# A change to a kernel

A Trainium2 kernel in raw Bass. Each change is traced through the code before it is run; then its result is given, and at the end why.

## The inputs

From the reference program:

~~~python
D_MODEL = 1024
BATCH = 1
SEQ = 1024
DEPTH = 1
EXPAND = 2
D_INNER = EXPAND * D_MODEL
D_CONV = D_INNER // 2
D_RET = D_INNER - D_CONV
RET_HEADS = 4
RET_QK_DIM = 256
RET_V_DIM = D_RET // RET_HEADS
CONV_WIDTH = 31
CHUNK = 128
ROPE_BASE = 10000.0
NORM_EPS = 1e-6
N_IN = 3 * D_CONV + 2 * RET_HEADS * RET_QK_DIM + 2 * D_RET
_first_inputs = first_inputs
_narrow_inputs = first_inputs
CHUNK_2 = 64
D_MIX = D_MODEL
HEAD_DIM = 64
GROUP_W = D_MIX // 4
A_GROUPS = GROUP_W // HEAD_DIM
A_BLOCK = 128
B_HEADS = GROUP_W // HEAD_DIM
B_PREV_CHUNKS = 8
B_BAND = (B_PREV_CHUNKS + 1) * CHUNK_2
REL_CLIP = 128
C_HEADS = GROUP_W // HEAD_DIM
IDX_HEADS = 8
IDX_DIM = 64
TOPK_MAX = 256
Q_BLOCK = 128
T5_BUCKETS = 32
T5_MAX_DIST = 128
N_MEM = 256
M_HEADS = GROUP_W // HEAD_DIM
DEEPNORM_ALPHA = (2 * DEPTH) ** 0.25
DEEPNORM_BETA = (8 * DEPTH) ** -0.25
LN_EPS = 1e-5
D_IN = sum(SPLITS)
_first_inputs_2 = second_inputs
_narrow_inputs_2 = second_inputs
CHUNK_3 = 64
D_FF = 2816
def setup_inputs(seed=0):
    out = dict(first_inputs(seed))
    for name, value in second_inputs(seed + 1).items():
        if name != "x":
            out[name + "_2"] = value
    for name, value in third_inputs(seed + 2).items():
        if name != "x":
            out[name + "_3"] = value
    return out
def setup_inputs(seed=0):
    import zlib
    import numpy as np
    out = dict(_drawn_inputs(seed))
    spreads = {}
    factors = {}
    for name, (base, spread) in spreads.items():
        noise = np.random.default_rng([zlib.crc32(name.encode()), seed]).standard_normal(out[name].shape)
        drawn = base * np.exp(spread * noise) if base else spread * noise
        out[name] = __import__('jax').numpy.asarray(drawn.astype(out[name].dtype))
    for name, factor in factors.items():
        out[name] = (out[name] * factor).astype(out[name].dtype)
    return out
~~~

## The kernel

This version passes the check below. Parts that the changes do not touch are left out, as marked.

~~~python
from contextlib import ExitStack
import numpy as np
import concourse.bass as bass
from concourse import mybir
F32 = mybir.dt.float32
F32R = mybir.dt.float32r
I32 = mybir.dt.int32
ACT = mybir.ActivationFunctionType
ALU = mybir.AluOpType
AXX = mybir.AxisListType.X
P = 128
S = 1024
D = 1024
KT = D // P
# ... lines 15 to 19 left out
RET_DK = 256
# ... lines 21 to 44 left out
        self.eng, self.sem, self.n = eng, sem, 0
# ... lines 46 to 56 left out
def build(nc, a, out):
    top = ExitStack()
    held = []
    def sem(name):
        held.append(nc.alloc_semaphore(name))
        return held[-1]
# ... lines 63 to 66 left out
    def at(kb, name, shape, dt=F32):
        size = 4 * int(np.prod(shape[1:]))
        assert kb * 1024 + size <= 206 * 1024, (name, kb, size)
        return nc.alloc_sbuf_tensor_at(name, shape, dt, offset=17 * 1024 + int(kb * 1024))
    with top:
# ... lines 72 to 79 left out
        pair = [top.enter_context(nc.psum_tensor(f"pair{i}", [P, 2, HALF], F32)) for i in range(4)]
        def col(name, i=None, n=1):
            at, count = COL[name]
            return cols[:, at:at + count] if i is None else cols[:, at + i:at + i + n]
        def flat(pr):
            return pr[:, :, :].rearrange("p a b -> p (a b)")
# ... lines 86 to 143 left out
        def open_scalar(act):
# ... lines 145 to 147 left out
            def deviation(half):
# ... lines 149 to 151 left out
                nc.scalar.activation(rstd[:, 4 * half:4 * half + 4], ss[:, 4 * half:4 * half + 4], ACT.Sqrt, bias=eps6[:],
                                     scale=1.0 / D).then_inc(std_done, 1)
            def modulated(k):
                j, i = divmod(k, 2)
                act.wait_ge(g1_ok, j + 1)
                for to, done in ((u_hi[:, k, :], u_hi_ok), (xT[:, k, :], u_raw_ok)):
                    nc.scalar.activation(to, xT[:, k, :], ACT.Identity, bias=msum[:, j, i:i + 1],
                                         scale=g1[:, k:k + 1]).then_inc(done, 1)
# ... lines 160 to 163 left out
            nc.scalar.activation(cact[:], col("c"), ACT.Silu).then_inc(cact_ok, 1)
# ... lines 165 to 168 left out
            for t in range(TT):
                act.wait_ge(xt_mm, t + 1)
                nc.scalar.activation(xT[:, :, t * P:(t + 1) * P],
                                     flat(pair[XT_PAIR[t % 3]]).rearrange("p (k s) -> p k s", s=P),
                                     ACT.Copy).then_inc(xt_ok, 1)
# ... lines 174 to 363 left out
        def high_part(act, n):
# ... lines 365 to 367 left out
            nc.scalar.activation(slot_view(w_parts[0], n), slot_view(wt, n), ACT.Copy).then_inc(job_hi, 1)
# ... lines 369 to 381 left out
        with nc.Block() as block:
            @block.sync
            def _(sp):
                open_sync(sp)
            @block.tensor
            def _(pe):
                open_tensor(pe)
            @block.scalar
            def _(act):
                open_scalar(act)
            @block.vector
            def _(dve):
# ... lines 394 to 466 left out
        def first_scalar(act):
# ... lines 468 to 473 left out
            for n in range(N_JOBS):
# ... lines 475 to 478 left out
                if n < GLU:
                    act.wait_ge(job_mm, n + 1)
                    if n % 2 == 0:
# ... lines 482 to 484 left out
                        nc.scalar.activation(sig[:], flat(pair_of(n)), ACT.Sigmoid).then_inc(sig_ok, 1)
                elif n < V0:
# ... lines 487 to 493 left out
                    nc.scalar.activation(qk_st[:, 2 * (i % 2) + s, :], flat(pair_of(n)), ACT.Copy,
                                         scale=1.0 if i < KT // 2 else RET_DK ** -0.5).then_inc(evac, 1)
                elif n < G0:
                    m = n - V0
                    if m % KT == KT - 1:
                        for t in range(TT):
                            act.wait_ge(v_mm, m // KT * TT + t + 1)
                            nc.scalar.activation(v[:, t, m // KT * HALF:(m // KT + 1) * HALF],
                                                 pair[t // 2][:, t % 2, :], ACT.Copy).then_inc(evac, 1)
                else:
# ... lines 504 to 509 left out
                    nc.scalar.activation(qk_st[:, m % 2, :], flat(pair_of(n)), ACT.Silu).then_inc(evac, 1)
# ... lines 511 to 519 left out
                if n == G0 + 9:
                    act.wait_ge(sq_mm, 1)
                    nc.scalar.activation(inv[:], flat(pair[3]), ACT.Sqrt, bias=eps6[:]).then_inc(std_ok, 1)
                if n in (G0 + 10, G0 + 11):
                    for k in range((n - G0 - 10) * 4, (n - G0 - 9) * 4):
                        act.wait_ge(scaled_ok, k + 1)
                        nc.scalar.activation(cT[:, k, :], cT[:, k, :], ACT.Silu, bias=col("conv_ln_b", k),
                                             scale=col("conv_ln_g", k)).then_inc(act_ok, 1)
        def first_vector(dve):
# ... lines 529 to 552 left out
            def center():
                dve.wait_ge(mu_mm, 1)
                for k in range(KT):
                    nc.vector.tensor_tensor(cT[:, k, :], cT[:, k, :], flat(pair[2]), ALU.subtract).then_inc(cent_ok, 1)
# ... lines 557 to 566 left out
            def scale():
# ... lines 568 to 596 left out
            for n in range(N_JOBS):
                if 1 <= n < N_JOBS - 2:
                    low_part(dve, n + 2)
                if n < GLU and n % 2:
# ... lines 601 to 603 left out
                    nc.vector.tensor_tensor(aT[:, i, PAD:], flat(pair_of(n)), sig[:], ALU.mult).then_inc(evac, 1)
# ... lines 605 to 781 left out
        def ret_scalar(act):
# ... lines 783 to 789 left out
            def decays(c):
                act.wait_ge(kt_mm, c + 1)
                for h in range(HEADS):
                    nc.scalar.activation(kd[:, h, :], pair[0][:, h // 2, h % 2 * RET_DK:(h % 2 + 1) * RET_DK],
                                         ACT.Copy, scale=dec[:, HEADS + h:HEADS + h + 1]).then_inc(kd_ok, 1)
            def point_high(j):
# ... lines 796 to 798 left out
                nc.scalar.activation(whole(pw_parts[0], j % 2), whole(wt, j % 2), ACT.Copy).then_inc(pw_hi, 1)
            decays(0)
            act.wait_ge(act_ok, KT)
            for c in range(TT):
# ... lines 803 to 810 left out
                if 1 <= c <= 4:
                    for k in (2 * c - 2, 2 * c - 1):
                        nc.scalar.activation(c_hi[:, k, :], cT[:, k, :], ACT.Copy).then_inc(c_hi_ok, 1)
# ... lines 814 to 819 left out
        def ret_vector(dve):
# ... lines 821 to 870 left out
            for j in range(KT):
# ... lines 872 to 875 left out
                nc.vector.tensor_tensor(ycT[:, j, :], flat(pw_pair[j % 2]), cgate[:, j % 2, :],
# ... lines 877 to 885 left out
        def project_out(tag, lhs, w_tile, w_order, w_loads, res_src, xt, tmp, small, g_bc, b_bc, g_src, b_src, dst,
# ... lines 887 to 911 left out
            def run_sync(sp):
                for i, (to, src, _) in enumerate(w_loads):
# ... lines 914 to 927 left out
            def run_tensor(pe, tail=()):
# ... lines 929 to 946 left out
                for n, k in enumerate(w_order):
# ... lines 948 to 960 left out
                for t in range(2, TT):
                    pe.wait_ge(res_ok, t - 1)
                    for h in range(2):
                        for n, k in enumerate(w_order):
# ... lines 965 to 980 left out
            def evacuate(act, t):
                act.wait_ge(tr_mm, t + 1)
                nc.scalar.activation((hT[0] if parts else hT)[:, :, t * P:(t + 1) * P],
                                     flat(pair[2]).rearrange("p (k s) -> p k s", s=P), ACT.Copy).then_inc(tr_ok, 1)
                if t >= raw_from:
                    nc.scalar.activation(raw[:, :, t * P:(t + 1) * P],
                                         flat(pair[2]).rearrange("p (k s) -> p k s", s=P), ACT.Copy).then_inc(raw_ok, 1)
            def run_scalar(act, ahead=None, at_tile=None):
                if split:
                    for j in range(len(late)):
# ... lines 991 to 993 left out
                        high, _, source = part(j)
                        nc.scalar.activation(high, source, ACT.Copy).then_inc(part_hi, 1)
# ... lines 996 to 1003 left out
                for t in range(TT):
                    if first_norm:
# ... lines 1006 to 1008 left out
                        nc.scalar.activation(sd, sq_, ACT.Sqrt, bias=eps6[:], scale=1.0 / D).then_inc(norm_sd, 1)
                    act.wait_ge(norm_in, t + 1)
                    nc.scalar.activation(sd, mv_[:, 1:2], ACT.Sqrt, bias=eps5[:]).then_inc(norm_sd, 1)
                    if t and hT is not None:
                        evacuate(act, t - 1)
                    if at_tile:
                        at_tile(act, t)
                if hT is not None:
                    evacuate(act, TT - 1)
            def run_vector(dve):
# ... lines 1019 to 1025 left out
                def low_part(t):
                    dve.wait_ge(tr_ok, t + 1)
                    nc.vector.tensor_tensor(hT[1][:, :, t * P:(t + 1) * P],
                                            flat(pair[2]).rearrange("p (k s) -> p k s", s=P),
                                            hT[0][:, :, t * P:(t + 1) * P].bitcast(F32),
                                            ALU.subtract).then_inc(lo_ok, 1)
                for t in range(TT):
                    x_ = xt[:, t % ring, :]
                    y_ = flat(pair[t % 2])
# ... lines 1035 to 1063 left out
        def first_parts(pool, early, own, raw_w, w_parts, raw_x, x_parts, x_ready):
            chain = Count(pool, own)
            ones = ones_col[:].broadcast_to([P, D])
            for i, (raw, (high, low)) in enumerate(zip(raw_w + [raw_x], w_parts + [x_parts])):
                if i in (0, len(raw_w)):
                    pool.wait_ge(*(x_ready if i else early))
                chain.then(nc.gpsimd.tensor_tensor(high, raw, ones[:, 0:raw.shape[1]], ALU.mult))
                nc.gpsimd.tensor_tensor(low, raw, high.bitcast(F32), ALU.subtract)
# ... lines 1072 to 1076 left out
        xo = [at(kb, f"xo{i}", [P, D]) for i, kb in enumerate((169, 173, 177))]
# ... lines 1078 to 1085 left out
        ch_hi, ch_lo, ch_mm, ch_out, h2_lo_ok = (sem(x) for x in ("ch_hi", "ch_lo", "ch_mm", "ch_out", "h2_lo_ok"))
# ... lines 1087 to 1163 left out
        def tr_bank(t, b):
            return pair[1][:, b, :] if t < TT - 1 else pair[CH_PAIR[1 + b]][:, 1, :]
        def out_tensor(pe):
# ... lines 1167 to 1174 left out
            for n in range(N_STEPS):
# ... lines 1176 to 1183 left out
                for j, t in enumerate(O_GROUPS[g]):
# ... lines 1185 to 1210 left out
            bank, w_hi, w_lo = pair[CH_PAIR[0]][:, 1, :], ch_hi_of(0), ch_part_lo[0]
# ... lines 1212 to 1217 left out
            last.then_inc(ch_mm, 1)
            for n in range(1, 3):
                channel(pe, n, 1)
        def out_scalar(act):
            at_high = [0]
            def highs(upto):
                for n in range(at_high[0], min(upto, N_SPLITS)):
# ... lines 1225 to 1232 left out
                    nc.scalar.activation(wo_parts[0][:, n % 2, :], wo_raw[:, n % 2, :], ACT.Copy).then_inc(wo_hi_ok, 1)
                    if n < NK:
                        nc.scalar.activation(x_parts(k)[0][:, k % KT, :], (ycT if k < KT else yrT)[:, k % KT, :],
                                             ACT.Copy).then_inc(x_hi_ok, 1)
                at_high[0] = max(at_high[0], min(upto, N_SPLITS))
            def evacuate(t):
                act.wait_ge(tr_mm, t + 1)
                if t < TT - 1:
                    nc.scalar.activation(h2_parts[0][:, :, t * P:(t + 1) * P],
                                         flat(pair[1]).rearrange("p (k s) -> p k s", s=P), ACT.Copy).then_inc(tr_ok, 1)
                    return
                for b in range(2):
                    last = nc.scalar.activation(h2_parts[0][:, 4 * b:4 * b + 4, t * P:(t + 1) * P],
                                                tr_bank(t, b).rearrange("p (k s) -> p k s", s=P), ACT.Copy)
                last.then_inc(tr_ok, 1)
            act.wait_ge(gated, TT)
            for g, tokens in enumerate(O_GROUPS):
# ... lines 1250 to 1254 left out
                for j, t in enumerate(tokens):
# ... lines 1256 to 1263 left out
                nc.scalar.activation(sd1, ssq, ACT.Sqrt, bias=eps6[:], scale=1.0 / D).then_inc(rms_ok, 1)
# ... lines 1265 to 1269 left out
                for j, t in enumerate(tokens):
                    highs(at0 + 12 + j)
                    evacuate(t)
# ... lines 1273 to 1275 left out
        def out_vector(dve):
            def add(j, t):
# ... lines 1278 to 1281 left out
                nc.vector.tensor_tensor(tmp1[:], flat(bank_of[j]), gate_bc[:], ALU.mult).then_inc(gate_ok, 1)
# ... lines 1283 to 1300 left out
            def low_part(t):
                dve.wait_ge(tr_ok, t + 1)
                if t < TT - 1:
                    nc.vector.tensor_tensor(h2_parts[1][:, :, t * P:(t + 1) * P],
                                            flat(pair[1]).rearrange("p (k s) -> p k s", s=P),
# ... lines 1306 to 1317 left out
            for g, tokens in enumerate(O_GROUPS):
                at0 = NEW * (g + 1)
                if g:
                    for j, t in enumerate(O_GROUPS[g - 1]):
# ... lines 1322 to 1326 left out
                for j, t in enumerate(tokens[1:]):
# ... lines 1328 to 1334 left out
                for j, t in enumerate(tokens):
                    normalize(j, t)
                    out_lows(dve, at0 + 4 + j)
                for j, t in enumerate(tokens):
# ... lines 1339 to 1344 left out
                for j, t in enumerate(tokens):
# ... lines 1346 to 1358 left out
        top_f = at(15.625, "top_f", [P, 2, 6])
        def chan(name, i=0):
            return T2[name][0] + i
        def chan_at(o):
            if chan("iq") <= o < chan("mq"):
                return 84 + 4 * (o - chan("iq"))
            return 100 if o == chan("ik") else 20 + 4 * (o - chan("mq")) if o >= chan("mq") else 84 + 4 * o
        chT = [at(chan_at(o), f"ch{o}", [P, S]) for o in range(25)]
        relu = at(104, "relu", [P, 2, S])
        mem_sb = at(84, "mem_sb", [P, 2, D])
        memT = at(92, "memT", [P, KT, MEM])
        w_km = at(100, "w_km", [P, 2, D])
        w_vm = at(108, "w_vm", [P, KT, MEM])
# ... lines 1372 to 1380 left out
        ch_part_lo = [at(kb, f"ch_lo{i}", [P, KT, P], F32R) for i, kb in enumerate((5, 9, 201))]
        ch_part_hi = [at(kb, f"ch_hi{i}", [P, KT, P], F32R) for i, kb in enumerate((177, 104, 108, 176.5, 180.5))]
# ... lines 1383 to 1389 left out
        QB = [chan("bq"), chan("bq", 1), chan("cq"), chan("cq", 1), chan("mq"), chan("mq", 1)] + \
            [chan("iq", i) for i in range(4)]
        logits = [(t, g) for t in range(2, TT) for g in range(8)]
        groups = [("iq", 4, ACT.Identity, 0.125), ("ik", 1, ACT.Identity, 1.0), ("cg", 2, ACT.Silu, 1.0),
                  ("a_u", 2, ACT.Gelu_apprx_tanh, 1.0), ("a_g", 2, ACT.Silu, 1.0), ("bq", 2, ACT.Identity, 0.125),
                  ("bk", 2, ACT.Identity, 1.0), ("bg", 2, ACT.Silu, 1.0), ("cq", 2, ACT.Identity, 0.125),
                  ("ck", 2, ACT.Identity, 1.0), ("mq", 2, ACT.Identity, 0.125), ("mg", 2, ACT.Silu, 1.0)]
        channels = [(chan(name, i), func, scale) for name, count, func, scale in groups for i in range(count)]
        N_TIES, TIES_AHEAD = 6 * (TT - 2), 36
        N_CH, LATE, FILL = len(channels), 21, (5, 6)
        SGU_AT = 19
        CH_PAIR = [2, 0, 3, 1, 2, 3, 3] + [n % 4 for n in range(7, SGU_AT)] + [2, 3, 0, 1, 2, 3]
        mixedT = at(52, "mixedT", [P, KT, S])
# ... lines 1403 to 1406 left out
        a_in, a_gelu, a_sd, a_mv, a_v_ok, a_mm, a_own, ws_ok, a_mul, a_mixed = (sem(x) for x in (
            "a_in", "a_gelu", "a_sd", "a_mv", "a_v_ok", "a_mm", "a_own", "ws_ok", "a_mul", "a_mixed"))
# ... lines 1409 to 1413 left out
        def channel_weights(sp, n):
            if n >= 3:
                sp.wait_ge(ch_mm, n - 2)
            sp.dma_start(ch_raw[n % 3], a["w_ch2"][channels[n][0], :, :].rearrange("p (k c) -> p k c", k=KT))\
                .then_inc(ch_w[n % 3], 16)
        def channel_high(act, n):
            act.wait_ge(ch_w[n % 3], 16 * (n // 3 + 1))
            if n >= 3:
                act.wait_ge(ch_mm, max(1, n - 1))
            nc.scalar.activation(ch_hi_of(n)[:], ch_raw[n % 3], ACT.Copy).then_inc(ch_hi, 1)
        def channel_step(pe, n, i):
            h, k = divmod(i, KT)
            if i == 0:
                pe.wait_ge(ch_lo, n + 1)
                used = [m for m in range(n) if CH_PAIR[m] == CH_PAIR[n]]
                if used:
                    pe.wait_ge(ch_out, used[-1] + 1)
            last = products(pair[CH_PAIR[n]][:, h, :], [ch_hi_of(n)[:, k, :], ch_part_lo[n % 3][:, k, :]],
                            [x[:, k, h * HALF:(h + 1) * HALF] for x in h2_parts], k, KT)
            if i == 2 * KT - 1:
                last.then_inc(ch_mm, 1)
# ... lines 1435 to 1437 left out
        def mix_sync(sp):
# ... lines 1439 to 1454 left out
            for n in range(10, N_CH):
                channel_weights(sp, n)
        def mix_gpsimd(pool):
            for n in range(N_CH):
                pool.wait_ge(ch_hi, n + 1)
                nc.gpsimd.tensor_tensor(ch_part_lo[n % 3][:], ch_raw[n % 3], ch_hi_of(n)[:].bitcast(F32),
                                        ALU.subtract).then_inc(ch_lo, 1)
            pool.wait_ge(ch_mm, N_CH)
            for c in range(2):
# ... lines 1464 to 1471 stand in the diff
            return (NR0, N_R2) if n else (0, NR0)
        def mix_tensor(pe):
            def row_projection(step, n):
# ... lines 1475 to 1488 left out
            pe.wait_ge(ch_out, 3)
            row_projection(0, 1)
            pe.wait_ge(ch_out, 5)
# ... lines 1492 to 1494 left out
            for n in range(0, len(logits), 2):
# ... lines 1496 to 1498 left out
                for c0 in range(0, (t + 1) * P, HALF):
                    w = min(HALF, (t + 1) * P - c0)
                    for r in (0, 64):
                        last = nc.tensor.matmul(pair[(n + r // 64) % 3][:, c0 // HALF, 0:w],
                                                chT[chan("iq", g // 2)][r:r + 64, t * P:(t + 1) * P],
                                                chT[chan("ik")][r:r + 64, c0:c0 + w], start=True, stop=True)
# ... lines 1505 to 1510 left out
            pe.wait_ge(ch_out, 7)
# ... lines 1512 to 1536 left out
            pe.wait_ge(ch_out, 18)
# ... lines 1538 to 1552 left out
            for n in range(SGU_AT, N_CH):
                if n in (LATE, LATE + 1):
                    pe.wait_ge(a_mul, n - LATE + 1)
                for h in range(2):
                    channel(pe, n, h)
        def mix_scalar(act):
            def row_high(step, n):
                act.wait_ge(wr_in, 16 * (step + 1))
                nc.scalar.activation(w_row[n][0][:], w_row[n][1][:], ACT.Copy).then_inc(row_hi, 1)
            def evacuate(n):
                o, func, scale = channels[n]
                act.wait_ge(ch_mm, n + 1)
                nc.scalar.activation(chT[o][:], flat(pair[CH_PAIR[n]]), func, bias=col("b_in_2", o),
                                     scale=scale).then_inc(ch_out, 1)
# ... lines 1567 to 1569 left out
            for n in range(5):
                act.wait_ge(ch_mm, n + 1)
# ... lines 1572 to 1576 left out
                evacuate(n)
            for n, (t, g) in enumerate(logits):
# ... lines 1579 to 1582 left out
                nc.scalar.activation(relu[:, n % 2, 0:w], flat(pair[n % 3])[:, 0:w], ACT.Relu).then_inc(relu_ok, 1)
                if n == 16:
                    row_high(1, 0)
                if n == 33:
                    act.wait_ge(ch_mm, 6)
                    channel_high(act, 7)
                    evacuate(5)
            act.wait_ge(ch_mm, 7)
            channel_high(act, 8)
            evacuate(6)
            for m in range(2):
                act.wait_ge(memT_mm, m + 1)
                nc.scalar.activation(memT[:, :, m * P:(m + 1) * P],
                                     flat(pair[1 + m]).rearrange("p (k s) -> p k s", s=P), ACT.Copy).then_inc(memT_ok, 1)
            for i in range(4):
                act.wait_ge(kv_mm, i + 1)
                nc.scalar.activation((kmT if i < 2 else vm)[:, i % 2, :], pair[1 + i // 2][:, i % 2, 0:MEM],
                                     ACT.Copy).then_inc(kv_ok, 1)
            act.wait_ge(row_ok, 2 * TT)
            nc.scalar.activation(row2[:, :, 0:MEM], row2[:, :, 0:MEM], ACT.Gelu_apprx_tanh).then_inc(a_gelu, 1)
            for n in range(7, N_CH):
                act.wait_ge(ch_mm, n + 1)
                if n + 2 < N_CH:
                    channel_high(act, n + 2)
                if n < LATE:
                    evacuate(n)
# ... lines 1609 to 1615 stand in the diff
            ROWS_AT = [2, 4, 5, 6, 7, 9, 10, 11]
            def row_low(step, n):
                dve.wait_ge(row_hi, step + 1)
                nc.vector.tensor_tensor(w_row[n][2][:], w_row[n][1][:], w_row[n][0][:].bitcast(F32),
# ... lines 1620 to 1647 left out
            def gate_product(c):
                dve.wait_ge(a_mm, c + 1)
                dve.wait_ge(ch_out, 9)
                u = chT[chan("a_u", c)][:]
                nc.vector.tensor_tensor(u, flat(pair[c]), u, ALU.mult).then_inc(a_mul, 1)
# ... lines 1653 to 1660 left out
            for n, o in enumerate(QB):
                last = nc.vector.tensor_scalar(col("b_in_2", o), col("b_in_2", o), 0.125, None, ALU.mult)
# ... lines 1663 to 1673 left out
            for n, (t, g) in enumerate(logits):
# ... lines 1675 to 1721 left out
            for t in range(2, TT):
                count(32, t, thr[:, t - 2:t - 1].bitcast(F32), ALU.is_gt)
            dve.wait_ge(counts_ok, 6 * 33)
# ... lines 1725 to 1730 stand in the diff
            least, room = top_i[:, 0, t - 2:t - 1].bitcast(F32), top_f[:, 1, t - 2:t - 1]
            dve.wait_ge(tie_step, n + 1)
            if i == 0:
# ... lines 1734 to 1743 left out
            else:
                nc.vector.tensor_scalar(sc, sc, 1.0, -NEG, ALU.subtract, ALU.mult).then_inc(tie_step, 1)
        bias_b = [at(201, "bias_b0", [P, 2, BAND]), at(46, "bias_b1", [P, 2, BAND])]
        t5 = at(84, "t5", [P, HEADS, S])
        w_o2 = at(116, "w_o2", [P, KT, D])
        w_o2_ahead = [at(kb, f"w_o2_{k}", [P, D]) for k, kb in ((6, 180), (7, 201))]
        w_o2_hi = [at(kb, f"w_o2_hi{k}", [P, D], F32R) for k, kb in enumerate((36, 40, 24, 28, 32, 16, 20, 44))]
        w_o2_lo = at(116, "w_o2_lo", [P, KT, D], F32R)
        x2_first = [at(13 + i, f"x2_first{i}", [P, 2 * P], F32R)[:] for i in range(2)]
        def w_o2_tile(k):
            return w_o2_ahead[k - 6][:] if k >= 6 else w_o2[:, k, :]
        small_x = at(177, "small_x", [P, 32])
        nmax, sums, mx, rsum = small_x[:, 0:4], small_x[:, 4:12], small_x[:, 12:16], small_x[:, 16:24]
        sums_rep = at(178, "sums_rep", [P, 2, 2, 64])
        gated_rep = at(179, "gated_rep", [P, 2, P])
        def chan_keys(name):
            return lambda h: chT[chan(name, h // 2)][64 * (h % 2):64 * (h % 2) + 64, :]
# ... lines 1761 to 1765 left out
        group_m = {"q": chan("mq"), "gate": chan("mg"), "out": 6, "span": lambda t: (0, 2), "bias": None, "mask": None,
                   "keys": lambda h: kmT[64 * (h % 2):64 * (h % 2) + 64, h // 2, :],
                   "v": lambda kt, h: vm[:, kt, h * 64:(h + 1) * 64], "s": s_x, "pt": pt_x}
        group_b = {"q": chan("bq"), "gate": chan("bg"), "out": 2, "span": lambda t: (max(0, t - 4), min(t + 1, 5)),
                   "bias": lambda h, t, w: bias_b[h // 2][:, h % 2, BAND - w:BAND], "mask": lambda t: None,
                   "keys": chan_keys("bk"), "v": row_values("bv"), "s": s_x, "pt": pt_x}
        group_c = {"q": chan("cq"), "gate": chan("cg"), "out": 4, "span": lambda t: (0, t + 1),
# ... lines 1773 to 1776 left out
        N_ITEMS, FIRST_B, FIRST_C = len(at_items), 2 * TT, 4 * TT
# ... lines 1778 to 1790 left out
            biased.append(biased[-1] + (2 if at_items[n][0]["bias"] else 0))
        at_bias = [sem(f"at_bias{i}") for i in range(2)]
        at_c, atsc_mm, drained, maxed, sc_max, ex_ok = (sem("at_" + x) for x in (
# ... lines 1794 to 1800 stand in the diff
            return pair[3][:, m % 2, P:2 * P]
        def score_banks(n):
            if width(n) > HALF:
# ... lines 1804 to 1808 left out
        def score_view(n, hh):
            b = score_banks(n)
            return flat(pair[hh])[:, b[0] * HALF:b[0] * HALF + width(n)]
        def attend_sync(sp):
            sp.wait_ge(ch_mm, N_CH)
            sp.dma_start(bias_b[1][:], a["bias_b"][:, 2:4, :]).then_inc(at_bias[1], 16)
            sp.dma_start(bias_b[0][:], a["bias_b"][:, 0:2, :]).then_inc(at_bias[0], 16)
# ... lines 1816 to 1823 stand in the diff
                first, _ = g["span"](t)
                before = free_when(n)
                if before is not None:
# ... lines 1827 to 1830 left out
                for c0 in range(0, width(n), HALF):
                    w = min(HALF, width(n) - c0)
                    for hh in range(2):
                        r = 64 * hh
                        last = nc.tensor.matmul(pair[hh][:, score_banks(n)[c0 // HALF], 0:w],
                                                chT[g["q"] + p][r:r + 64, t * P:(t + 1) * P],
# ... lines 1837 to 1840 left out
            def transposes(n, hh):
                for u in units_of[n]:
                    _, h_, k0, count = units[u]
# ... lines 1844 to 1853 left out
            def values(n):
# ... lines 1855 to 1861 left out
                        last = nc.tensor.matmul(o_slot(n)[64 * hh:64 * hh + 64, :], g["v"](first + k, 2 * p + hh),
                                                g["pt"][:, n % 2 * 2 + hh, k * P:(k + 1) * P],
                                                start=(k == 0), stop=(k == tiles - 1))
# ... lines 1865 to 1876 stand in the diff
                    values(n - 2)
                if 0 <= n - 1 < N_ITEMS:
                    transposes(n - 1, 1)
        def attend_scalar(act):
# ... lines 1881 to 1889 left out
            def copies(n, hh):
                for u in units_of[n]:
                    _, h_, k0, count = units[u]
                    if h_ != hh:
                        continue
                    act.wait_ge(attr_mm, u + 1)
                    if n >= 2:
                        act.wait_ge(pv_mm, n - 1)
# ... lines 1898 to 1903 stand in the diff
                    if n < N_ITEMS:
                        exponent(n, hh)
        def attend_vector(dve):
            def maxima(n, hh):
# ... lines 1908 to 1915 left out
                else:
# ... lines 1917 to 1919 left out
                    if mask is None:
                        nc.vector.tensor_tensor_reduce(out=s_, in0=p_, in1=bias, scale=1.0, scalar=LOWEST,
# ... lines 1922 to 1924 left out
                    else:
# ... lines 1926 to 1928 left out
                        nc.vector.tensor_tensor_reduce(out=s_, in0=s_, in1=mask, scale=1.0, scalar=LOWEST,
# ... lines 1930 to 1941 left out
            def mix(n):
# ... lines 1943 to 1945 left out
                nc.vector.tensor_tensor(gated_rep[:, n % 2, :], rep_slot(n), chT[g["gate"] + p][:, tok],
                                        ALU.mult).then_inc(rep_ok, 1)
                dve.wait_ge(rep_ok, n + 1)
                nc.vector.tensor_tensor(mixedT[:, g["out"] + p, tok], o_slot(n), gated_rep[:, n % 2, :],
                                        ALU.mult).then_inc(mixed_ok, 1)
            for n in range(N_ITEMS + 3):
                if n == FIRST_B:
                    for i, b in enumerate(bias_b):
# ... lines 1954 to 1957 left out
                if n == FIRST_C:
# ... lines 1959 to 1971 left out
        with nc.Block() as block:
            @block.sync
            def _(sp):
# ... lines 1975 to 1980 left out
            def _(pe):
# ... lines 1982 to 1987 left out
            def _(act):
# ... lines 1989 to 1994 left out
            def _(dve):
# ... lines 1996 to 2001 left out
            def _(pool):
# ... lines 2003 to 2017 left out
        second_out = project_out("out2", lambda k, t: mixedT[:, k, t * P:(t + 1) * P], w_o2_tile,
                    [0, 1, 6, 7, 2, 3, 4, 5],
                    [(w_o2[:, k:k + 2, :], a["w_out2"][:, k:k + 2, :], n) for n, k in ((4, 2), (6, 4))], h2,
                    at(152, "xt2", [P, 2, D]), None, at(160, "small4", [P, 32]), at(161, "lg2", [P, D]),
                    at(165, "lb2", [P, D]), a["ln_g2"], a["ln_b2"], h3, hT=h3T, alpha=ALPHA,
                    bias=(at(169, "bo2", [P, D]), a["b_out2"]),
                    prefetch=first_of_third,
                    split={"raw": mixedT, "first": x2_first,
                           "x": (lambda k: h3T[0][:, k, :], lambda k: mixed_lo[:, k, :]),
                           "w": (lambda k: w_o2_hi[k][:], lambda k: w_o2_lo[:, k, :])})
        p3 = at(16, "p3", [P, 2 * KT, S])
        masks = at(80, "masks", [P, LEVELS + 1, P], I32)
        win = [at(136 + 4.125 * i, f"win{i}", [P, S + 16]) for i in range(2)]
        pool_inv = at(15, "pool_inv", [P, 4, 16])
        pool_w = at(13, "pool_w", [P, 4, P])
        lbs = at(4.25, "lbs", [P, 8, 4])
        p3_raw = [wt[:, 0, :, :], wt[:, 1, :, :], at(116, "p3_raw", [P, KT, P])[:]]
        p3_lo = [at(kb, f"p3_lo{i}", [P, KT, P], F32R)[:] for i, kb in enumerate((5, 9, 116))]
        p3_hi_at = [at(kb, f"p3_hi{i}", [P, KT, P], F32R)[:] for i, kb in enumerate((120, 124, 48, 148))]
# ... lines 2037 to 2061 left out
        def upto(n, which):
            return sum(which(kind) for _, kind in items[:max(0, n + 1)])
# ... lines 2064 to 2098 left out
        with nc.Block() as block:
            @block.sync
            def _(sp):
# ... lines 2102 to 2112 left out
            def _(pool):
# ... lines 2114 to 2139 left out
                first_parts(pool, (wo3_early, 32), wo3_own, [w_o3[:, k, :] for k in range(2)],
                            [(w_o3_hi[:, k, :], w_o3_lo[:, k, :]) for k in range(2)], y3T[:, 0, 0:2 * P], x3_first, (pool_ok, 4))
            @block.tensor
            def _(pe):
# ... lines 2144 to 2255 left out
            def _(act):
                def high(n):
# ... lines 2258 to 2262 left out
                    nc.scalar.activation(half_slot3(p3_hi(n), n), raw_slot(n), ACT.Copy).then_inc(w3_hi, 1)
                def exponents(n):
                    h, kind = items[n]
                    e = dec_e[:, n % N_DEC, :]
                    if has_diff(kind):
# ... lines 2268 to 2270 left out
                        nc.scalar.activation(e, e, ACT.Exp, scale=-1.0).then_inc(exp_ok, 1)
# ... lines 2272 to 2278 left out
                def rows(n):
# ... lines 2280 to 2282 left out
                    nc.scalar.activation(decay(n), flat(pair[2 + n % 2]), ACT.Copy).then_inc(rows_ok, 1)
# ... lines 2284 to 2289 left out
                for w in range(N_T3):
# ... lines 2291 to 2293 left out
                    for i, n in enumerate(todo):
# ... lines 2295 to 2303 left out
                    nc.scalar.activation(p3[:, P3_ORDER[w], :], flat(p3_pair(w)),
                                         (ACT.Copy, ACT.Silu, ACT.Sigmoid, ACT.Silu)[P3_ORDER[w] // 4]).then_inc(p3_out, 1)
# ... lines 2306 to 2308 left out
                for i, t in enumerate(I_ORDER):
                    if t % 2 == 0:
                        act.wait_ge(i_mm, i + 1)
                        nc.scalar.activation(vi[:, t, :], pair[t // 2][:, t % 2, :], ACT.Copy).then_inc(i_out, 1)
                for c in range(TT):
# ... lines 2314 to 2321 left out
                    nc.scalar.activation(sd3, ms3, ACT.Sqrt, bias=eps6[:], scale=1.0 / P).then_inc(sd3_ok, 1)
                    if c < 4:
                        act.wait_ge(pool_mm, c + 1)
                        nc.scalar.activation(y3T[:, c, :], flat(pair[3]), ACT.Copy,
                                             scale=col("pool_scale", c)).then_inc(pool_ok, 1)
            @block.vector
            def _(dve):
                second_out[3](dve)
                own = Count(dve, lb_dve)
                lb0, lb1 = col("hgrn_lb")[:, 0:4], col("hgrn_lb")[:, 4:8]
# ... lines 2332 to 2343 left out
                for g, w in enumerate(POOL_WINDOWS):
# ... lines 2345 to 2402 left out
                def merge(n):
# ... lines 2404 to 2409 left out
                    if kind == "diag":
                        nc.vector.copy_predicated(score[:, h, :].rearrange("p (c s) -> p c s", s=P),
                                                  masks[:, 0:1, :].broadcast_to([P, TT, P]),
                                                  flat(pair[2 + n % 2]).rearrange("p (c s) -> p c s", s=P))\
# ... lines 2414 to 2436 left out
                for i, t in enumerate(I_ORDER):
# ... lines 2438 to 2443 left out
                def gate(c):
                    dve.wait_ge(ot3_mm, c + 1)
                    tok = slice(c * P, (c + 1) * P)
                    nc.vector.scalar_tensor_tensor(y3T[:, 4:8, tok],
                                                   pair[2][:, 0, :].rearrange("p (h s) -> p h s", s=P),
                                                   col("hgrn_gnorm"), p3[:, GT:GT + HEADS, tok], ALU.mult,
# ... lines 2450 to 2485 left out
        up_parts = [[at(kb, f"up_{name}{n}", [P, KT, P], F32R)[:] for name, kb in zip(("hi", "lo"), places)]
                    for n, places in enumerate(((156, 80), (201, 9), (184, 172), (176, 180)))]
# ... lines 2488 to 2495 left out
        t_parts = {name: [at(kb, f"{name}_{part}", [P, 4, HALF], F32R)[:] for part, kb in zip(("hi", "lo"), places)]
                   for name, places in (("t3", (88, 96)), ("t2", (104, 112)), ("t1", (80, 136)), ("t4", (128, 120)))}
        tile3_raw = at(144, "tile3_raw", [P, KT, P])
        t_sums = {name: at(kb, f"{name}_raw", [P, 4, HALF])[:]
                  for name, kb in (("t3", 96), ("t2", 112), ("t1", 136), ("t4", 120))}
# ... lines 2501 to 2539 left out
        def two(kb, name, dt=F32):
            return at(kb, name, [P, 2, HALF], dt)[:]
        def apart(kb, name, dt=F32):
            return at(kb, name, [P, 2, D], dt)[:, :, 0:HALF]
        def one(kb, name, dt=F32):
            return at(kb, name, [P, 1, HALF], dt)[:]
# ... lines 2546 to 2548 left out
        wb = [two(kb, f"wb{c}") for c, kb in enumerate((80, 84, 164, 168))] + [apart(50, "wb4"), one(14, "wb5")]
        xc = [apart(kb, f"xc{c}") for c, kb in enumerate((34, 42, 66, 74, 18))] + [one(26, "xc5")]
# ... lines 2551 to 2553 left out
        slots = [[two(88 + 16 * s + 4 * i, f"dn_{part}{s}", F32R) for i, part in enumerate(("x_hi", "x_lo", "w_hi", "w_lo"))]
                 for s in range(2)]
        last_slots = [[apart(kb, f"dn_last2_{i}", F32R) for i, kb in enumerate((34, 42, 66, 74))],
                      [two(120 + 4 * i, f"dn_last3_{i}", F32R) for i in range(4)],
                      [two(142 + 4 * i, f"dn_last4_{i}", F32R) for i in range(4)],
                      [one(kb, f"dn_last5_{i}", F32R) for i, kb in enumerate((136, 138, 158, 160))]]
# ... lines 2560 to 2754 left out
        def up_scalar(act):
            def linear(n):
                act.wait_ge(up_mm, n + 1)
                nc.scalar.activation(ua[:, n, :], flat(pair[up_pairs[n]]), ACT.Identity, bias=bias_col(n),
                                     scale=tile_cols(n, 2)).then_inc(lin_ok, 1)
# ... lines 2760 to 2762 left out
            def t_high(name, n):
# ... lines 2764 to 2766 left out
                nc.scalar.activation(t_parts[name][0], t_sums[name], ACT.Copy).then_inc(t_hi, 1)
# ... lines 2768 to 2775 left out
            def tile_high(n):
                act.wait_ge(up_w[n % 2], 32)
                nc.scalar.activation(up_parts[n][0], wt[:, 0, :, :] if n == 2 else tile3_raw[:], ACT.Copy).then_inc(up_hi2, 1)
            def high(w, j):
# ... lines 2780 to 2787 left out
                nc.scalar.activation(op_hi[j], operand(w, j), ACT.Copy).then_inc(op_hi_ok, 1)
            def keep(w, i):
# ... lines 2790 to 2795 left out
                nc.scalar.activation(kept[i], bank, ACT.Copy).then_inc(kept_ok, 1)
            def last_copy(w):
# ... lines 2798 to 2800 left out
                nc.scalar.activation(c_raw[:, 0, HALF:], banks(w)[1], ACT.Copy).then_inc(last_ok, 1)
            def linear_of(w, i):
# ... lines 2803 to 2807 left out
                nc.scalar.activation(c_lin[:, i, :], c_raw[:, i, :], ACT.Identity, bias=bias_col(2 * q + i),
                                     scale=tile_cols(2 * q + i, 2)).then_inc(lin_ok, 1)
# ... lines 2810 to 3014 left out
        def down_high(act, p, c):
            n = p * NC + c
            x_hi, _, w_hi, _ = dn_slot(p, c)
# ... lines 3018 to 3030 left out
            nc.scalar.activation(w_hi, w_side[p][c], ACT.Copy).then_inc(dn_hi_ok, 1)
# ... lines 3032 to 3035 left out
            nc.scalar.activation(x_hi, x_side[p][c], ACT.Copy).then_inc(dn_hi_ok, 1)
# ... lines 3037 to 3270 left out
        with nc.Block() as block:
            @block.sync
            def _(sp):
# ... lines 3274 to 3276 left out
            def _(pool):
                up_gpsimd(pool)
            @block.tensor
            def _(pe):
                up_tensor(pe)
            @block.scalar
            def _(act):
                up_scalar(act)
            @block.vector
            def _(dve):
# ... lines 3287 to 3322 left out
def layout(x):
# ... lines 3324 to 3329 left out
    chan = ["a_u", "a_g", "bq", "bk", "bg", "cq", "ck", "cg", "iq", "mq", "mg", "ik", "ik"]
# ... lines 3331 to 3381 left out
~~~

## The check

Each version is built for the chip and then run in the instruction-level simulator with its race detector on. The run must end, and the outputs must be finite and agree with the reference within bounds. A version can fail by a data race, a semaphore race, a deadlock, NaN or inf, wrong values, a read of memory that it has not written, or a refusal by the build. The simulator fills memory that was never written with NaN and refuses most reads of bytes that still belong to an earlier tile.

## Change 1, to the kernel above

~~~diff
--- before.py
+++ after.py
@@ -1464,8 +1464,10 @@
                 pool.wait_ge(a_mul, c + 1)
                 nc.gpsimd.tensor_tensor(mixedT[:, c, :], chT[chan("a_u", c)][:], chT[chan("a_g", c)][:],
                                         ALU.mult).then_inc(a_mixed, 1)
-            first_parts(pool, (wo2_early, 64), wo2_own, [w_o2_tile(k) for k in range(2)],
-                        [(w_o2_hi[k][:], w_o2_lo[:, k, :]) for k in range(2)], mixedT[:, 0, 0:2 * P], x2_first, (a_mixed, 2))
+            for k in range(2):
+                pool.wait_ge(wo2_hi, k + 1)
+                nc.gpsimd.tensor_tensor(w_o2_lo[:, k, :], w_o2_tile(k), w_o2_hi[k][:].bitcast(F32), ALU.subtract)
+            first_parts(pool, (a_mixed, 2), wo2_own, [], [], mixedT[:, 0, 0:2 * P], x2_first, (a_mixed, 2))
         def row_bank(j):
             return pair[3 * (j % 4 // 2)][:, j % 2, :]
         def row_columns(n):
@@ -1609,7 +1611,7 @@
                 if n == 12:
                     act.wait_ge(a_mv, 1)
                     nc.scalar.activation(sda, mva[:, :, 1], ACT.Sqrt, bias=eps5[:]).then_inc(a_sd, 1)
-            for n in range(LATE, N_CH):
+            for n in range(LATE + 2, N_CH):
                 evacuate(n)
         def mix_vector(dve):
             chain = Count(dve, a_own)
@@ -1725,6 +1727,11 @@
             nc.vector.tensor_scalar(room, found, -1.0, float(TOPK), ALU.mult, ALU.add).then_inc(tie_step, 1)
             for n in range(TIES_AHEAD):
                 tie_operation(dve, n)
+            dve.wait_ge(ch_mm, N_CH)
+            for n in (LATE, LATE + 1):
+                o, _, scale = channels[n]
+                nc.vector.tensor_scalar(chT[o][:], flat(pair[CH_PAIR[n]]), scale, col("b_in_2", o), ALU.mult,
+                                        ALU.add).then_inc(mq_ok, 1)
         def tie_operation(dve, n):
             t, i = 2 + n // 6, n % 6
             sc, x = choice[:, SC_AT[t]:SC_AT[t] + (t + 1) * P], tie[:, 0:(t + 1) * P]
@@ -1794,7 +1801,8 @@
             "t5", "sc", "drained", "maxed", "max", "exp"))
         attr_mm, pt_ok, pv_mm, inv_sums, rs_ok, rep_ok, mixed_ok, corner_ok = (sem("at_" + x) for x in (
             "tr", "pt", "pv", "inv", "rs", "rep", "mixed", "corner"))
-        wo2_early, wo2_own = sem("wo2_early"), sem("wo2_own")
+        wo2_first, wo2_early, wo2_hi, wo2_own, mq_ok = (sem(x) for x in (
+            "wo2_first", "wo2_early", "wo2_hi", "wo2_own", "mq_ok"))
         def o_slot(m):
             return pair[3][:, m % 2, 0:P]
         def rep_slot(m):
@@ -1816,8 +1824,11 @@
             sp.wait_ge(a_mixed, 2)
             sp.dma_start(t5[:], a["bias_c"]).then_inc(at_c, 16)
             sp.wait_ge(mixed_ok, FIRST_C)
-            for k in (0, 1, 6, 7):
+            for k in (0, 1):
+                sp.dma_start(w_o2_tile(k), a["w_out2"][:, k, :]).then_inc(wo2_first, 16)
+            for k in (6, 7):
                 sp.dma_start(w_o2_tile(k), a["w_out2"][:, k, :]).then_inc(wo2_early, 16)
+            sp.wait_ge(wo2_early, 32)
         def attend_tensor(pe):
             def scores(n):
                 g, t, p = at_items[n]
@@ -1865,12 +1876,12 @@
                 pe.wait_ge(rs_ok, n + 1)
                 nc.tensor.transpose(rep_slot(n), sums_rep[:, n % 2, :, :].rearrange("p h d -> p (h d)"),
                                     ident[:]).then_inc(pv_mm, 1)
-            pe.wait_ge(ch_out, N_CH - 2)
+            pe.wait_ge(mq_ok, 2)
             for n in range(N_ITEMS + 2):
                 if n < N_ITEMS:
                     scores(n)
                 if n == 0:
-                    pe.wait_ge(ch_out, N_CH)
+                    pe.wait_ge(ch_out, N_CH - 2)
                 if 0 <= n - 1 < N_ITEMS:
                     transposes(n - 1, 0)
                 if n >= 2:
@@ -1898,6 +1909,10 @@
                     nc.scalar.activation(at_items[n][0]["pt"][:, n % 2 * 2 + hh, k0 * P:(k0 + count) * P],
                                          t_bank[u % 2][:, 0:count * P], ACT.Copy).then_inc(pt_ok, 1)
             for n in range(N_ITEMS + 1):
+                if n == FIRST_C + 5:
+                    act.wait_ge(wo2_first, 32)
+                    for k in range(2):
+                        nc.scalar.activation(w_o2_hi[k][:], w_o2_tile(k), ACT.Copy).then_inc(wo2_hi, 1)
                 for hh in range(2):
                     if n >= 1:
                         copies(n - 1, hh)
~~~

### Trace

1. The diff, hunk by hunk.
 - `mix_gpsimd`: `first_parts` loses its two weight pairs. Pool now does only the subtractions into `w_o2_lo[:, k, :]` for k = 0, 1 after `wo2_hi`.
 - `mix_scalar`: the last loop drops n = 21, 22 and keeps 23, 24.
 - `mix_vector`: adds `tensor_scalar` from `pair[CH_PAIR[21]]` and `pair[CH_PAIR[22]]` into `chT[o]`, incrementing `mq_ok`.
 - Semaphores: `wo2_first`, `wo2_hi` and `mq_ok` are new.
 - `attend_sync`: k = 0, 1 count on `wo2_first`, k = 6, 7 on `wo2_early`; a wait of 32 ends it.
 - `attend_tensor`: waits `mq_ok` 2, then `ch_out` 23 instead of 25.
 - `attend_scalar`: at n = `FIRST_C + 5`, two Copy activations write `w_o2_hi[0]` and `w_o2_hi[1]`.

2. Which channels are 21 and 22? Group counts 4,1,2,2,2,2,2,2,2,2,2,2 sum to 25. iq is 0-3, ik 4, cg 5-6, a_u 7-8, a_g 9-10, bq 11-12, bk 13-14, bg 15-16, cq 17-18, ck 19-20, mq 21-22, mg 23-24. Both moved channels are mq: Identity with scale 0.125. The Vector form computes x * 0.125 + `col("b_in_2", o)`. `QB` includes both mq columns, so the bias is already scaled by 0.125, as the Identity form assumed. The values agree.

3. Is the Vector instruction legal? Input is fp32 PSUM, output fp32 SBUF, scalars one immediate and one [P, 1] pointer. There is one tensor input from PSUM, which the Trainium skill's PSUM page allows. Shapes are [P, 1024] on both sides.

4. Do the `ch_out` counts still work? ACT evacuates 0..20, then 23, 24, for a total of 23. `CH_PAIR` for 19..24 is 2,3,0,1,2,3. Channel 21 (pair 0) last followed 16: wait 17. Channel 22 (pair 1) followed 17: wait 18. Channel 23 (pair 2) followed 19: wait 20. Channel 24 (pair 3) followed 20: wait 21. None passes 21, which ACT reaches before the tail. The printed later wait is `pe.wait_ge(ch_out, N_CH - 2)` = 23, which is the exact total. An unseen wait for 25 cannot be checked; none is printed.

5. Can Vector's `wait_ge(ch_mm, N_CH)` hang? PE needs `a_mul` 1 and 2 for channels 21 and 22, from `gate_product`. Its call site is left out, but it belongs to `mix_vector`, and the new wait is appended after all of its earlier body. For the channels PE otherwise needs `ch_lo` from Pool and `ch_out` from ACT, neither of which needs `mq_ok`. The first `mq_ok` wait stands after all channels. No cycle.

6. Does Vector read bias columns that it scaled itself without a wait? The Vector page warns that same-engine read-after-write needs a semaphore. The columns are written long before. ACT evacuations use them and increment `ch_out`; PE waits up to 21 before finishing channel 24; Vector waits `ch_mm` 25. The exact ACT wait on the scaling lies in omitted lines, but ACT's own bias reads need it. The chain closes through `ch_mm`.

7. Who owned the bytes of `chT[mq]`? `chan_at` gives 20 and 24 KiB. The old ACT evacuation of these channels ran after its loop had waited `ch_mm` 25; Vector waits the same count. The PE reads of the h2 operands and row projections precede that increment in PE order, and matmuls complete in order by the skill's TensorE page. Closed.

8. PSUM: Vector reads pairs 0 and 1 while ACT reads pairs 2 and 3 (channels 23, 24). These are different banks. PE's `scores(0)` writes `pair[hh]`, pairs 0 and 1, only after `mq_ok` 2. Transposes and values follow `ch_out` 23, so mg's pairs are drained. No bank collision.

9. The old wait on `ch_out` 23 also ordered `kmT` and `vm` before the scores. Does the new one? ACT writes `kmT` before evacuating channel 7. PE waits `ch_out` 21 for channel 24, and ACT is strict FIFO, so `kmT` is ordered already. mg's values in `chT` are read by Vector in `mix`, after `pv_mm`, which PE increments after `ch_out` 23. Closed.

10. Weight DMAs. SP issues them after `mixed_ok` 32. `wo2_first` receives 2 x 16 and ACT waits for 32; `wo2_early` receives 2 x 16 and SP waits for 32. Both are full counts, as the DMA page asks, so no intermediate value is trusted. Tiles 6 and 7 used to be covered by Pool's wait of 64; now SP's final wait holds the block end.

11. Deadlock at ACT n = 37? `FIRST_C` = 4 * 8 = 32, and C has sixteen items if like the others, so the loop passes 37. SP needs `mix(31)`. Vector's loop ends at `N_ITEMS + 3`, which suggests `mix(n - 3)`: item 31 is mixed at n = 34. ACT has by then issued `exponent(36)`, and `copies(31)` came at n = 32. PE's `values(31)` stands at n = 33 and needs only ACT work up to about 32 or 33. `scores(34)` to `scores(36)` likewise need only drains from earlier items. Nothing that produces `mixed_ok` 32 needs ACT trip 37. Closed, with the exact mix lag unseen but bounded by 3.

12. ACT's new output: `w_o2_hi[0]` at 36..40 KiB, `[1]` at 40..44. `bias_b1` starts at 46. Pool formerly wrote these after DMAs issued behind `mixed_ok` 32; ACT now waits `wo2_first`, behind the same `mixed_ok` 32. All group m and b accesses to those bytes are finished, ACT's own included, through that chain.

13. Pool: `w_o2_lo[:, k, :]` and `w_o2[:, k, :]` share 116 + 4k KiB. Could Pool overwrite raw data before ACT reads it? `pool.wait_ge(wo2_hi, k + 1)` follows the completion of ACT's copy k. The subtraction is elementwise in place, at identical addresses. The DMA write is ordered through ACT's wait on `wo2_first`. All operands are SBUF, so GpSimd may use them.

14. `first_parts` with empty lists: one pair, i = 0, `len(raw_w)` = 0, so it waits `early` = (`a_mixed`, 2). `mixedT[:, 0, 0:256]` is ready, written by Pool itself and waited for. `x2_first` at 13 and 14 KiB is still written after `wo2_hi` 2, hence after `mixed_ok` 32 as before. `chain.then` covers high before low on `wo2_own`, now with one count less; the visible use of that semaphore is only this Count. Pool's two subtractions and the x work touch disjoint bytes.

15. Names and space: the closures use `mq_ok` and `wo2_hi`, which are assigned before the Block runs. No SBUF is added. Three semaphores are added; the live total cannot be formed, since the release code is left out.

16. Weighing. The riskiest access is Pool's in-place `w_o2_lo` write over the raw tile, closed by `pool.wait_ge(wo2_hi, k + 1)`. Next is the `chT[mq]` write, closed by `dve.wait_ge(ch_mm, N_CH)`, and the score reads, closed by `pe.wait_ge(mq_ok, 2)`. What remains are unseen `ch_out` waits and the semaphore total. The forecast is a pass.

Verdict before the run: it passes the check (chance of passing: 86 in 100).

### Result

The version passed the check. It also gave the right result on a Trainium2 chip.

## Why change 1 passed

A near version failed with a data race:

~~~text
RaceCondition: Single-core race (core 0)
READ(ch8_641) without proper synchronization with prior op WRITE(w_o2_lo0_698) which is Pool instruction #42, but this READ is only synchronized with Pool instructions through #38.
Prior Instruction I-14005 :  PL TensorTensor wait:S[wo2_own]>=1 out=[dt.float32r@w_o2_lo0_698_set:[[1024, 128], [1, 1024]]] in=[dt.float32@w_o2_687_set:[[8192, 128], [1, 1024]], dt.float32@w_o2_hi0_690_set:[[1024, 128], [1, 1024]]] op=AluOpType.subtract 
[cut]
~~~

From that version to this one (the hunks that bear on the fault; 6 others are left out):

~~~diff
--- before.py
+++ after.py
@@ -1465,6 +1465,8 @@
                 nc.gpsimd.tensor_tensor(mixedT[:, c, :], chT[chan("a_u", c)][:], chT[chan("a_g", c)][:],
                                         ALU.mult).then_inc(a_mixed, 1)
-            first_parts(pool, (wo2_first, 32), wo2_own, [w_o2_tile(k) for k in range(2)],
-                        [(w_o2_hi[k][:], w_o2_lo(k)) for k in range(2)], mixedT[:, 0, 0:2 * P], x2_first, (a_mixed, 2))
+            for k in range(2):
+                pool.wait_ge(wo2_hi, k + 1)
+                nc.gpsimd.tensor_tensor(w_o2_lo[:, k, :], w_o2_tile(k), w_o2_hi[k][:].bitcast(F32), ALU.subtract)
+            first_parts(pool, (a_mixed, 2), wo2_own, [], [], mixedT[:, 0, 0:2 * P], x2_first, (a_mixed, 2))
         def row_bank(j):
             return pair[3 * (j % 4 // 2)][:, j % 2, :]
@@ -1745,9 +1755,7 @@
         w_o2 = at(116, "w_o2", [P, KT, D])
         w_o2_ahead = [at(kb, f"w_o2_{k}", [P, D]) for k, kb in ((6, 180), (7, 201))]
-        w_o2_hi = [at(kb, f"w_o2_hi{k}", [P, D], F32R) for k, kb in enumerate((140, 144, 24, 28, 32, 16, 20, 44))]
-        w_o2_lo_at = [at(116 + 4 * k if k < 6 else 12 + 4 * k, f"w_o2_lo{k}", [P, D], F32R) for k in range(KT)]
-        x2_first = [at(kb, f"x2_first{i}", [P, 2 * P], F32R)[:] for i, kb in enumerate((51, 148))]
-        def w_o2_lo(k):
-            return w_o2_lo_at[k][:]
+        w_o2_hi = [at(kb, f"w_o2_hi{k}", [P, D], F32R) for k, kb in enumerate((36, 40, 24, 28, 32, 16, 20, 44))]
+        w_o2_lo = at(116, "w_o2_lo", [P, KT, D], F32R)
+        x2_first = [at(13 + i, f"x2_first{i}", [P, 2 * P], F32R)[:] for i in range(2)]
         def w_o2_tile(k):
             return w_o2_ahead[k - 6][:] if k >= 6 else w_o2[:, k, :]
@@ -1813,9 +1822,9 @@
             sp.dma_start(bias_b[1][:], a["bias_b"][:, 2:4, :]).then_inc(at_bias[1], 16)
             sp.dma_start(bias_b[0][:], a["bias_b"][:, 0:2, :]).then_inc(at_bias[0], 16)
-            for k in (0, 1):
-                sp.dma_start(w_o2_tile(k), a["w_out2"][:, k, :]).then_inc(wo2_first, 16)
             sp.wait_ge(a_mixed, 2)
             sp.dma_start(t5[:], a["bias_c"]).then_inc(at_c, 16)
             sp.wait_ge(mixed_ok, FIRST_C)
+            for k in (0, 1):
+                sp.dma_start(w_o2_tile(k), a["w_out2"][:, k, :]).then_inc(wo2_first, 16)
             for k in (6, 7):
                 sp.dma_start(w_o2_tile(k), a["w_out2"][:, k, :]).then_inc(wo2_early, 16)
@@ -1901,4 +1910,8 @@
                                          t_bank[u % 2][:, 0:count * P], ACT.Copy).then_inc(pt_ok, 1)
             for n in range(N_ITEMS + 1):
+                if n == FIRST_C + 5:
+                    act.wait_ge(wo2_first, 32)
+                    for k in range(2):
+                        nc.scalar.activation(w_o2_hi[k][:], w_o2_tile(k), ACT.Copy).then_inc(wo2_hi, 1)
                 for hh in range(2):
                     if n >= 1:
~~~

The easiest place to break is when weight tile 0 arrives and when its low part is written. `w_o2` and `w_o2_lo` both start at 116 KiB. By `84 + 4 * o`, `ch8` is also at 84 + 32 = 116 KiB. The order of names in `layout` makes `ch8` likely the first `bg` gate, which Vector reads in `mix` for group B; T2's values are not printed.

`sp.wait_ge(mixed_ok, FIRST_C)` keeps it right. Its 32 counts cover all group m and B items, and only then does SP load tiles 0 and 1. ACT waits for `wo2_first` 32 before writing the high parts. Pool then waits `wo2_hi` k + 1 before its in-place subtraction.

In the near version the two loads stood before `sp.wait_ge(mixed_ok, FIRST_C)`, and Pool's `first_parts` waited only for `wo2_first` 32. The message names that subtraction, I-14005, writing `w_o2_lo0_698`, against a read of `ch8_641` synchronized with Pool only through #38, while the write is #42.

The moved mq evacuations hold too. `dve.wait_ge(ch_mm, N_CH)` orders the Vector reads after the matmuls, and `pe.wait_ge(mq_ok, 2)` orders the scores after them.

The trace in hindsight. The forecast was right. Steps 10 to 13 decided it: the loads sit behind `mixed_ok` 32, and ACT and Pool follow through `wo2_first` and `wo2_hi`. They never set the 116 KiB bytes against `ch8`, the pair the near version raced on; step 13 compared them only with the raw tile.

Step 14 is false in "with one count less": `chain.then` ran for three pairs before (two weights and x) and runs for one now, two fewer. Its conclusion stands.

The pass settles, for the simulator, the left-out `ch_out` waits of step 4, the bias wait of step 6, the mix lag of step 11, the earlier owners of 36 to 44 KiB in step 12 and the semaphore total of step 15. The separate chip run also gave the right result.

To carry over. When a prefetch and its in-place split land on bytes that channels held, compute which channel shares each address, and check that the load waits for that channel's last reader and not only for the matmuls that produced it.
